# Semaphore waits in the expert (MoE) loop on the tensor, scalar and vector engines, and the synchronisation of the output accumulator

A Trainium2 kernel in raw Bass, reviewed for correctness before it was run.

## The reference

~~~python
import math
import jax, jax.numpy as jnp
from jax import lax
import numpy as np
D_MODEL = 1024
BATCH = 1
SEQ = 256
DEPTH = 2
BRANCH_WIDTH = 512
N_BRANCHES = 3
HEAD_DIM = 64
NSA_HEADS = BRANCH_WIDTH // HEAD_DIM
NSA_KV_GROUPS = 2
NSA_GROUP = NSA_HEADS // NSA_KV_GROUPS
NSA_WIDTH = NSA_HEADS * HEAD_DIM
CMP_LEN = 32
CMP_STRIDE = 16
SLC_BLOCK = 64
SLC_TOPN = 16
WINDOW = 512
CMP_HIDDEN = 256
Q_BLOCK = 128
CONV_WIDTH = BRANCH_WIDTH
CONV_K = 3
RET_HEADS = 4
RET_HEAD_DIM = BRANCH_WIDTH // RET_HEADS
RET_WIDTH = RET_HEADS * RET_HEAD_DIM
RET_CHUNK = 128
ROPE_BASE = 10000.0
D_FF = 3584
N_EXPERTS = 8
TOP_K = 2
N_DENSE = (DEPTH + 1) // 2
N_MOE = DEPTH // 2
LN_EPS = 1e-5
ALPHA = (2.0 * DEPTH) ** 0.25
BETA = (8.0 * DEPTH) ** -0.25
SPLIT_SIZES = (NSA_WIDTH, 6 * NSA_KV_GROUPS * HEAD_DIM, 3 * NSA_HEADS,
               CONV_WIDTH, CONV_WIDTH, CONV_WIDTH,
               RET_WIDTH, RET_WIDTH, RET_WIDTH, RET_WIDTH,
               N_BRANCHES * D_MODEL)
IN_COLS = sum(SPLIT_SIZES)
kernel_name = "hybrid_nsa_conv_retention_moe_deepnorm"
def split_points():
    pts, acc = [], 0
    for s in SPLIT_SIZES[:-1]:
        acc += s
        pts.append(acc)
    return pts
def layer_norm(x, g, b):
    xf = x.astype(jnp.float32)
    mu = xf.mean(-1, keepdims=True)
    var = jnp.square(xf - mu).mean(-1, keepdims=True)
    return ((xf - mu) * lax.rsqrt(var + LN_EPS)).astype(x.dtype) * g + b
def masked_softmax(s, mask):
    s = jnp.where(mask, s.astype(jnp.float32), -jnp.inf)
    m = jnp.max(s, axis=-1, keepdims=True)
    m = jnp.where(jnp.isfinite(m), m, 0.0)
    p = jnp.exp(s - m)
    return p / jnp.maximum(p.sum(-1, keepdims=True), 1e-30)
def nsa_compress(kv, pos, w1, b1, w2, b2):
    b, t, g, dh = kv.shape
    chunks = kv.reshape(b, t // CMP_STRIDE, CMP_STRIDE, g, dh)
    blocks = jnp.concatenate([chunks[:, :-1], chunks[:, 1:]], axis=2) + pos[:, None, :]
    nc = blocks.shape[1]
    flat = blocks.transpose(0, 1, 3, 2, 4).reshape(b, nc, g, CMP_LEN * dh)
    hid = jax.nn.gelu(flat @ w1 + b1)
    return hid @ w2 + b2
def nsa_attention(q, k_cmp, v_cmp, k_slc, v_slc, k_win, v_win, gates):
    b, t, h, dh = q.shape
    G, R = NSA_KV_GROUPS, NSA_GROUP
    qg = q.reshape(b, t, G, R, dh).transpose(0, 2, 3, 1, 4) * (dh ** -0.5)
    kc = k_cmp.transpose(0, 2, 1, 3)
    vc = v_cmp.transpose(0, 2, 1, 3)
    nc = kc.shape[2]
    n_sel = t // SLC_BLOCK
    topn = min(SLC_TOPN, n_sel)
    ratio = SLC_BLOCK // CMP_STRIDE
    ks = k_slc.transpose(0, 2, 1, 3).reshape(b, G, n_sel, SLC_BLOCK, dh)
    vs = v_slc.transpose(0, 2, 1, 3).reshape(b, G, n_sel, SLC_BLOCK, dh)
    pad_w = ((0, 0), (0, 0), (WINDOW, 0), (0, 0))
    kw = jnp.pad(k_win.transpose(0, 2, 1, 3), pad_w)
    vw = jnp.pad(v_win.transpose(0, 2, 1, 3), pad_w)
    cmp_end = jnp.arange(nc) * CMP_STRIDE + CMP_LEN - 1
    right_pad = ratio * (n_sel + 1) - 1 - nc
    b_idx = jnp.arange(b)[:, None, None, None]
    g_idx = jnp.arange(G)[None, :, None, None]
    j_blk = jnp.arange(n_sel)
    def block_fn(qb):
        q0 = qb * Q_BLOCK
        tq = q0 + jnp.arange(Q_BLOCK)
        qq = lax.dynamic_slice_in_dim(qg, q0, Q_BLOCK, axis=3)
        s_c = jnp.einsum('bgrqd,bgnd->bgrqn', qq, kc)
        p_c = masked_softmax(s_c, cmp_end[None, :] <= tq[:, None])
        o_c = jnp.einsum('bgrqn,bgnd->bgrqd', p_c.astype(vc.dtype), vc)
        p_grp = p_c.sum(axis=2)
        p_pad = jnp.pad(p_grp, ((0, 0), (0, 0), (0, 0), (1, right_pad)))
        P = p_pad.reshape(b, G, Q_BLOCK, n_sel + 1, ratio)
        score = (P[..., :n_sel, 0] + 2.0 * (P[..., :n_sel, 1] + P[..., :n_sel, 2] + P[..., :n_sel, 3])
                 + P[..., 1:, 0])
        cur = tq // SLC_BLOCK
        valid = j_blk[None, :] <= cur[:, None]
        forced = (j_blk[None, :] == 0) | (j_blk[None, :] == cur[:, None]) | (j_blk[None, :] == cur[:, None] - 1)
        score = jnp.where(forced, 1e9, score)
        score = jnp.where(valid, score, -1.0)
        _, idx = lax.top_k(score, topn)
        k_sel = ks[b_idx, g_idx, idx]
        v_sel = vs[b_idx, g_idx, idx]
        s_s = jnp.einsum('bgrqd,bgqnkd->bgrqnk', qq, k_sel).reshape(b, G, R, Q_BLOCK, -1)
        kpos_s = idx[..., None] * SLC_BLOCK + jnp.arange(SLC_BLOCK)
        m_s = (kpos_s <= tq[None, None, :, None, None]).reshape(b, G, 1, Q_BLOCK, -1)
        p_s = masked_softmax(s_s, m_s).reshape(b, G, R, Q_BLOCK, topn, SLC_BLOCK)
        o_s = jnp.einsum('bgrqnk,bgqnkd->bgrqd', p_s.astype(v_sel.dtype), v_sel)
        kwb = lax.dynamic_slice_in_dim(kw, q0, Q_BLOCK + WINDOW, axis=2)
        vwb = lax.dynamic_slice_in_dim(vw, q0, Q_BLOCK + WINDOW, axis=2)
        kpos_w = q0 - WINDOW + jnp.arange(Q_BLOCK + WINDOW)
        m_w = ((kpos_w[None, :] <= tq[:, None]) & (kpos_w[None, :] > tq[:, None] - WINDOW)
               & (kpos_w[None, :] >= 0))
        s_w = jnp.einsum('bgrqd,bgkd->bgrqk', qq, kwb)
        p_w = masked_softmax(s_w, m_w)
        o_w = jnp.einsum('bgrqk,bgkd->bgrqd', p_w.astype(vwb.dtype), vwb)
        return o_c, o_s, o_w
    o_c, o_s, o_w = lax.map(block_fn, jnp.arange(t // Q_BLOCK))
    def to_bthd(o):
        return o.transpose(1, 0, 4, 2, 3, 5).reshape(b, t, h, dh)
    y = gates[..., 0:1] * to_bthd(o_c) + gates[..., 1:2] * to_bthd(o_s) + gates[..., 2:3] * to_bthd(o_w)
    return y.reshape(b, t, h * dh)
def short_conv(bx, cx, hx, w_conv):
    u = cx * hx
    y = lax.conv_general_dilated(u, w_conv[:, None, :], window_strides=(1,), padding=((CONV_K - 1, 0),),
                                 dimension_numbers=('NWC', 'WIO', 'NWC'), feature_group_count=CONV_WIDTH)
    return bx * y
def rotary(x, pos):
    d = x.shape[-1]
    inv = ROPE_BASE ** (-jnp.arange(0, d, 2, dtype=jnp.float32) / d)
    ang = pos.astype(jnp.float32)[:, None] * inv[None, :]
    cos = jnp.cos(ang)[None, :, None, :].astype(x.dtype)
    sin = jnp.sin(ang)[None, :, None, :].astype(x.dtype)
    x1, x2 = x[..., : d // 2], x[..., d // 2:]
    return jnp.concatenate([x1 * cos - x2 * sin, x1 * sin + x2 * cos], axis=-1)
def retention(q, k, v):
    b, t, h, d = q.shape
    C = RET_CHUNK
    n = t // C
    log_g = jnp.log(1.0 - 2.0 ** (-5.0 - jnp.arange(h, dtype=jnp.float32)))
    idx = jnp.arange(C, dtype=jnp.float32)
    diff = idx[:, None] - idx[None, :]
    decay_in = jnp.where(diff >= 0, jnp.exp(log_g[:, None, None] * jnp.maximum(diff, 0.0)), 0.0)
    q_dec = jnp.exp(log_g[:, None] * (idx + 1.0))[None, :, :, None]
    k_dec = jnp.exp(log_g[:, None] * (C - 1.0 - idx))[None, :, :, None]
    chunk_dec = jnp.exp(log_g * C)[None, :, None, None]
    def chunks(a):
        return a.astype(jnp.float32).reshape(b, n, C, h, d).transpose(1, 0, 3, 2, 4)
    def step(state, inp):
        qi, ki, vi = inp
        inner = jnp.einsum('bhqd,bhkd->bhqk', qi, ki) * decay_in
        o = jnp.einsum('bhqk,bhkd->bhqd', inner, vi) + jnp.einsum('bhqd,bhde->bhqe', qi, state) * q_dec
        state = state * chunk_dec + jnp.einsum('bhkd,bhke->bhde', ki * k_dec, vi)
        return state, o
    state0 = jnp.zeros((b, h, d, d), jnp.float32)
    _, o = lax.scan(step, state0, (chunks(q), chunks(k), chunks(v)))
    return o.transpose(1, 0, 3, 2, 4).reshape(b, t, h, d).astype(q.dtype)
def group_norm(o, g, bias):
    of = o.astype(jnp.float32)
    mu = of.mean(-1, keepdims=True)
    var = jnp.square(of - mu).mean(-1, keepdims=True)
    y = ((of - mu) * lax.rsqrt(var + LN_EPS)).astype(o.dtype)
    return y.reshape(o.shape[0], o.shape[1], -1) * g + bias
def token_mixer(x, w_in, cmp_pos, cmp_w1, cmp_b1, cmp_w2, cmp_b2, conv_w, gn_g, gn_b, w_br, w_out):
    b, t, _ = x.shape
    hcat = x @ w_in
    (q, kv, ngate, cb, cc, ch, rq, rk, rv, rg, mgate) = jnp.split(hcat, split_points(), axis=-1)
    q = q.reshape(b, t, NSA_HEADS, HEAD_DIM)
    kv = kv.reshape(b, t, 3, 2, NSA_KV_GROUPS, HEAD_DIM)
    k_cmp = nsa_compress(kv[:, :, 0, 0], cmp_pos[0], cmp_w1[0], cmp_b1[0], cmp_w2[0], cmp_b2[0])
    v_cmp = nsa_compress(kv[:, :, 0, 1], cmp_pos[1], cmp_w1[1], cmp_b1[1], cmp_w2[1], cmp_b2[1])
    nsa_g = jax.nn.sigmoid(ngate).reshape(b, t, NSA_HEADS, 3)
    y_a = nsa_attention(q, k_cmp, v_cmp, kv[:, :, 1, 0], kv[:, :, 1, 1], kv[:, :, 2, 0], kv[:, :, 2, 1], nsa_g)
    y_b = short_conv(cb, cc, ch, conv_w)
    pos = jnp.arange(t)
    rq = rotary(rq.reshape(b, t, RET_HEADS, RET_HEAD_DIM), pos)
    rk = rotary(rk.reshape(b, t, RET_HEADS, RET_HEAD_DIM), pos) * (RET_HEAD_DIM ** -0.5)
    o_r = retention(rq, rk, rv.reshape(b, t, RET_HEADS, RET_HEAD_DIM))
    y_c = jax.nn.silu(rg) * group_norm(o_r, gn_g, gn_b)
    ys = jnp.stack([y_a, y_b, y_c], axis=2)
    proj = jnp.einsum('btcw,cwd->btcd', ys, w_br)
    gates = jax.nn.sigmoid(mgate).reshape(b, t, N_BRANCHES, D_MODEL)
    return jnp.sum(gates * proj, axis=2) @ w_out
def swiglu(x, w_gate, w_up, w_down):
    return (jax.nn.silu(x @ w_gate) * (x @ w_up)) @ w_down
def moe_swiglu(x, w_router, w_gate, w_up, w_down):
    logits = (x @ w_router).astype(jnp.float32)
    top_v, top_i = lax.top_k(logits, TOP_K)
    probs = jax.nn.softmax(top_v, axis=-1)
    combine = jnp.sum(jax.nn.one_hot(top_i, N_EXPERTS, dtype=jnp.float32) * probs[..., None], axis=-2)
    combine = combine.astype(x.dtype)
    out = jnp.zeros_like(x)
    for e in range(N_EXPERTS):
        out = out + combine[..., e:e + 1] * swiglu(x, w_gate[e], w_up[e], w_down[e])
    return out
def setup_inputs(seed: int = 0) -> dict:
    key = jax.random.key(seed)
    ks = jax.random.split(key, 24)
    f32 = jnp.float32
    def nrm(k, shape, scale):
        return jax.random.normal(k, shape, f32) * scale
    L = DEPTH
    return {
        "x": nrm(ks[0], (BATCH, SEQ, D_MODEL), 1.0),
        "w_in": nrm(ks[1], (L, D_MODEL, IN_COLS), D_MODEL ** -0.5),
        "cmp_pos": nrm(ks[2], (L, 2, CMP_LEN, HEAD_DIM), 0.1),
        "cmp_w1": nrm(ks[3], (L, 2, CMP_LEN * HEAD_DIM, CMP_HIDDEN), (CMP_LEN * HEAD_DIM) ** -0.5),
        "cmp_b1": nrm(ks[4], (L, 2, CMP_HIDDEN), 0.01),
        "cmp_w2": nrm(ks[5], (L, 2, CMP_HIDDEN, HEAD_DIM), CMP_HIDDEN ** -0.5),
        "cmp_b2": nrm(ks[6], (L, 2, HEAD_DIM), 0.01),
        "conv_w": nrm(ks[7], (L, CONV_K, CONV_WIDTH), CONV_K ** -0.5),
        "ret_gn_g": 1.0 + nrm(ks[8], (L, RET_WIDTH), 0.01),
        "ret_gn_b": nrm(ks[9], (L, RET_WIDTH), 0.01),
        "w_br": nrm(ks[10], (L, N_BRANCHES, BRANCH_WIDTH, D_MODEL), BETA * BRANCH_WIDTH ** -0.5),
        "w_out": nrm(ks[11], (L, D_MODEL, D_MODEL), BETA * D_MODEL ** -0.5),
        "ln1_g": 1.0 + nrm(ks[12], (L, D_MODEL), 0.01),
        "ln1_b": nrm(ks[13], (L, D_MODEL), 0.01),
        "ln2_g": 1.0 + nrm(ks[14], (L, D_MODEL), 0.01),
        "ln2_b": nrm(ks[15], (L, D_MODEL), 0.01),
        "ffn_gate": nrm(ks[16], (N_DENSE, D_MODEL, D_FF), D_MODEL ** -0.5),
        "ffn_up": nrm(ks[17], (N_DENSE, D_MODEL, D_FF), D_MODEL ** -0.5),
        "ffn_down": nrm(ks[18], (N_DENSE, D_FF, D_MODEL), BETA * D_FF ** -0.5),
        "moe_router": nrm(ks[19], (N_MOE, D_MODEL, N_EXPERTS), D_MODEL ** -0.5),
        "moe_gate": nrm(ks[20], (N_MOE, N_EXPERTS, D_MODEL, D_FF), D_MODEL ** -0.5),
        "moe_up": nrm(ks[21], (N_MOE, N_EXPERTS, D_MODEL, D_FF), D_MODEL ** -0.5),
        "moe_down": nrm(ks[22], (N_MOE, N_EXPERTS, D_FF, D_MODEL), BETA * D_FF ** -0.5),
    }
def reference(x, w_in, cmp_pos, cmp_w1, cmp_b1, cmp_w2, cmp_b2, conv_w, ret_gn_g, ret_gn_b, w_br, w_out,
              ln1_g, ln1_b, ln2_g, ln2_b, ffn_gate, ffn_up, ffn_down, moe_router, moe_gate, moe_up, moe_down):
    for l in range(DEPTH):
        m = token_mixer(x, w_in[l], cmp_pos[l], cmp_w1[l], cmp_b1[l], cmp_w2[l], cmp_b2[l], conv_w[l],
                        ret_gn_g[l], ret_gn_b[l], w_br[l], w_out[l])
        x = layer_norm(ALPHA * x + m, ln1_g[l], ln1_b[l])
        if l % 2 == 0:
            f = swiglu(x, ffn_gate[l // 2], ffn_up[l // 2], ffn_down[l // 2])
        else:
            f = moe_swiglu(x, moe_router[l // 2], moe_gate[l // 2], moe_up[l // 2], moe_down[l // 2])
        x = layer_norm(ALPHA * x + f, ln2_g[l], ln2_b[l])
    return x
_drawn_inputs = setup_inputs
def setup_inputs(seed=0):
    import zlib
    import numpy as np
    out = dict(_drawn_inputs(seed))
    spreads = {}
    factors = {'cmp_pos': 8.0,
     'cmp_b1': 41.564,
     'cmp_b2': 37.054,
     'ret_gn_g': 34.754,
     'ret_gn_b': 33.178,
     'ln1_g': 2.925,
     'ln2_g': 3.163,
     'ln2_b': 2.989,
     'ln1_b': 4.248}
    for name, (base, spread) in spreads.items():
        noise = np.random.default_rng([zlib.crc32(name.encode()), seed]).standard_normal(out[name].shape)
        drawn = base * np.exp(spread * noise) if base else spread * noise
        out[name] = __import__('jax').numpy.asarray(drawn.astype(out[name].dtype))
    for name, factor in factors.items():
        out[name] = (out[name] * factor).astype(out[name].dtype)
    return out
~~~

## The kernel before

This version passed the check below.

Parts that the change does not touch are left out, as marked.

~~~python
from contextlib import ExitStack
import numpy as np
import concourse.bass as bass
from concourse import mybir
F32 = mybir.dt.float32
F32R = mybir.dt.float32r
BF16 = mybir.dt.bfloat16
I32 = mybir.dt.int32
U32 = mybir.dt.uint32
ALU = mybir.AluOpType
ACT = mybir.ActivationFunctionType
AX_X = mybir.AxisListType.X
P = 128
D = 1024
T = 256
TT = T // P
L = 2
DK = D // P
WB = 512
DH = 64
NH = WB // DH
NG = 2
NR = NH // NG
CL, CS = 32, 16
NC = T // CS - 1
CH = 256
RH = 4
RD = WB // RH
FF = 3584
NB = FF // 512
NE = 8
NX = (2 * T) // (P + 1)
NI = NE + NX
EPS = 1e-5
ALPHA = (2.0 * L) ** 0.25
NEG = -1e30
assert T // 64 <= 16 and T <= 512
SUB = 2048
MIX = 46
FFN = 6 * NB
LAYER = MIX + FFN
MOE0 = LAYER + MIX
RING = 3
NTILES = (MOE0 + NE * FFN) // 2
ITEM_TILES = FFN // 2
PA = (0, 1)
SB = 2
TB = 4
YB = 6
MB = 7
ZM = 79
NORM_BANKS = (0, 1, 6, 7)
SCATTER = (MB, TB, TB + 1, YB)
UNITS = (["act"] * 2 + ["dve"] + ["act"] + ["dve"] + ["act"] + ["act"] * 2 + ["dve"] * 2 + ["dve"] * 2
         + ["dve"] * 4 + ["act"] * 2 + ["act"] * 2 + (["act"] * 2 + ["dve"] * 2) * 6)
NU = len(UNITS)
U_CONV_C, U_CONV_H, U_CONV_B, U_RQ, U_RK, U_RV, U_RG, U_BR = 6, 8, 10, 12, 14, 16, 18, 20
STEPS = []
for _qt in range(TT):
    STEPS += [("full", _qt, 0, 0), ("cmp", _qt, None, None), ("full", _qt, 0, 1), ("full", _qt, 1, 0),
              ("full", _qt, 1, 1)]
NS = len(STEPS)
STEP0 = 11
RET0 = STEP0 + 2 * NS + 1
GROUP_ENDS = [j for j, s in enumerate(STEPS) if s[0] == "full" and s[3] == 1]
BRANCH0 = 24
OUT0 = 42
FIRST_BRANCH, MID_BRANCH, LAST_BRANCH = 0, 1, 2
C_ID, C_DEC, C_COS, C_SIN, C_IOTA, C_IOTA8, C_TRI8, C_VALID = 0, 128, 1152, 1408, 1664, 1792, 1800, 1864
C_ONES = C_VALID + TT * NC
C_W = C_ONES + NC
B_ID, B_MASK, B_CMP, B_LT, B_ONE = 0, 128, 384, 384 + TT * NC, 512 + TT * NC
B_W = B_ONE + 128
S_POS, S_B1, S_W2K, S_W2V, S_B2K, S_CONV, S_GNG, S_GNB, S_B2V = 0, 256, 260, 516, 644, 645, 657, 661, 665
S_W = S_B2V + DH
# ... lines 76 to 90 left out
def trunk(nc, wstream, x, consts, constb, small, ln, router, out):
    with ExitStack() as ctx:
        def sb(name, shape, dt=F32):
            return ctx.enter_context(nc.sbuf_tensor(name, shape, dt))
        def sem(name):
            return ctx.enter_context(nc.semaphore(name))
# ... lines 97 to 103 left out
        X = sb("X", [P, TT, D])
# ... lines 105 to 108 left out
        V = sb("V", [P, 2, TT, P])
# ... lines 110 to 118 left out
        G = sb("G", [P, 4, T])
# ... lines 120 to 142 left out
        PS = ctx.enter_context(nc.psum_tensor("PS", [P, 8, 512], F32))
# ... lines 144 to 168 left out
        pickwT = rv[:, 1, 0:T]
        acc = merged[:, :, :].rearrange("p a t -> p (a t)").rearrange("p (t d) -> p t d", t=TT)
        xe_hi = xT_hi[:, :, 0:P]
        xe_lo = xT_lo[:, :, 0:P]
# ... lines 173 to 202 left out
        router_exp, router_exped = sem("router_exp"), sem("router_exped")
        pick_rdy, pickw_rdy, gather_ps, xe_hi_rdy, xe_rdy, wt_ps, wt_rdy = (
            sem(n) for n in ("pick_rdy", "pickw_rdy", "gather_ps", "xe_hi_rdy", "xe_rdy", "wt_ps", "wt_rdy"))
        esilu_rdy, ehid_rdy, et_ps, ehT_hi, ehT_rdy, y_rdy, scat_ps, acc_rdy = (
            sem(n) for n in ("esilu_rdy", "ehid_rdy", "et_ps", "ehT_hi", "ehT_rdy", "y_rdy", "scat_ps", "acc_rdy"))
        act_chain, dve_chain = sem("act_chain"), sem("dve_chain")
        def wait_landed(eng, sub):
# ... lines 210 to 215 left out
        def _(sp):
# ... lines 217 to 230 left out
            with sp.If(extra > 0):
                with sp.Fori(0, extra) as i:
                    e = sp.value_load(table[0:1, bass.ds(i, 1)], min_val=0, max_val=NE - 1)
                    with sp.Fori(0, ITEM_TILES // RING) as b:
                        for c in range(RING):
                            t = e * ITEM_TILES + b * RING + (MOE0 // 2 + c)
                            tile((NTILES + c) % RING, wstream[bass.ds(t, 1)].rearrange("a p c -> (a p) c"),
                                 i * ITEM_TILES + b * RING + (NTILES + c))
# ... lines 239 to 241 left out
        def _(pe):
# ... lines 243 to 494 left out
            def dense():
                f0 = MIX
                def up(b, s, which, first=False):
                    banks = (0, 1) if which == "gate" else (6, 7)
                    for n in range(2):
# ... lines 500 to 516 left out
                pe.wait_ge(xT_rdy, TT * 2 * 2)
                up(0, f0, "gate", True)
                up(0, f0 + 2, "up", True)
                up(1, f0 + 4, "gate")
                down(0, f0 + 6, True, False)
                with pe.Fori(1, NB - 1) as b:
                    s = b * 6 + (f0 + 2)
                    up(b, s, "up")
                    up(b + 1, s + 2, "gate")
                    down(b, s + 4, False, False)
                b = NB - 1
                up(b, f0 + 2 + 6 * b, "up")
                down(b, f0 + 4 + 6 * b, False, True)
            def router_logits():
                pe.wait_ge(xT_rdy, TT * 2 * 4)
                pe.wait_ge(wr_rdy, 1)
                for k in range(DK):
                    mm(PS[:, 0, 0:T], wr_hi[:, k, :], xT_hi[:, k, :], start=(k == 0), stop=False)
                    mm(PS[:, 0, 0:T], wr_hi[:, k, :], xT_lo[:, k, :], start=False, stop=False)
                    last = mm(PS[:, 0, 0:T], wr_lo[:, k, :], xT_hi[:, k, :], start=False, stop=(k == DK - 1))
                last.then_inc(log_ps, 1)
                pe.wait_ge(logT_rdy, 1)
                for t in range(TT):
                    last = nc.tensor.transpose(PS[:, 1, t * NE:(t + 1) * NE], logT[:, t * P:(t + 1) * P],
                                               ident[0:NE, 0:NE])
                last.then_inc(log2_ps, 1)
                pe.wait_ge(cnt_in, 1)
                m = [chosen_b[:, t, :] for t in range(TT)]
                mm(PS[:, 0, 0:NE], before, m[0], start=True, stop=True)
                mm(PS[:, 0, NE:2 * NE], before, m[1], start=True, stop=False)
                mm(PS[:, 0, NE:2 * NE], ones, m[0], start=False, stop=True)
                mm(PS[:, 0, 2 * NE:3 * NE], ones, m[0], start=True, stop=False)
                mm(PS[:, 0, 2 * NE:3 * NE], ones, m[1], start=False, stop=True).then_inc(cnt_ps, 1)
            def gather(i):
                pe.wait_ge(pick_rdy, i + 1)
                for k in range(DK):
                    for t in range(TT):
                        last = mm(PS[:, TB + k // 4, (k % 4) * P:(k % 4 + 1) * P], X[:, t, k * P:(k + 1) * P],
                                  pick[:, t, :], start=(t == 0), stop=(t == TT - 1))
                    if k % 4 == 3:
                        last.then_inc(gather_ps, 1)
            def experts():
                pe.wait_ge(table_rdy, 1)
                n_items = pe.value_load(table[0:1, NX + 1:NX + 2], min_val=NE, max_val=NI)
                gather(0)
                def lhs_x(k, t):
                    return xe_hi[:, k, :], xe_lo[:, k, :]
                def lhs_h(k, t):
                    return hT_hi[:, k * P:(k + 1) * P], hT_lo[:, k * P:(k + 1) * P]
                def up_half(s, at, bank, n):
                    sub_ready(s)
                    tm_block([(bank, 0, 0)], at % RING, lhs_x, range(4 * n, 4 * n + 4), 512, n == 0,
                             n == 1).then_inc(sub_used, 1)
                def hidden_transposes(n):
                    pe.wait_ge(ehid_rdy, n + 1)
                    for c in range(4):
                        last = nc.tensor.transpose(PS[:, YB, c * P:(c + 1) * P], hidden_e[:, c * P:(c + 1) * P], ident)
                    last.then_inc(et_ps, 1)
                def up(n, s, at):
                    pe.wait_ge(ehid_rdy, n)
                    for h in range(2):
                        up_half(s + h, at + h, 1, h)
                def down(n, s, at, first, final):
                    pe.wait_ge(ehT_rdy, n + 1)
                    for h in range(2):
                        sub_ready(s + h)
                        tm_block([(SB + c, 0, 512 * c) for c in range(2)], (at + h) % RING, lhs_h,
                                 (2 * h, 2 * h + 1), 1024, first and h == 0, final and h == 1).then_inc(sub_used, 1)
                def body(n, s, at, first=False):
                    up(n, s, at)
                    pe.wait_ge(esilu_rdy, n + 1)
                    up_half(s + 2, at + 2, 0, 0)
                    hidden_transposes(n)
                    up_half(s + 3, at + 3, 0, 1)
                    down(n, s + 4, at + 4, first, False)
                with pe.Fori(0, n_items) as i:
                    s0 = i * FFN + MOE0
                    pe.wait_ge(xe_rdy, i * 2 + 2)
                    pe.wait_ge(esilu_rdy, i * NB)
                    up_half(s0, MOE0, 0, 0)
                    up_half(s0 + 1, MOE0 + 1, 0, 1)
                    pe.wait_ge(pickw_rdy, i + 1)
                    pe.wait_ge(acc_rdy, i * 4)
                    for t in range(TT):
                        last = nc.tensor.transpose(PS[:, MB, t * P:(t + 1) * P], pickw[:, t, :], ident)
                    last.then_inc(wt_ps, 1)
                    body(i * NB, s0 + 2, MOE0 + 2, True)
                    with pe.Fori(1, NB - 1) as b:
                        body(i * NB + b, s0 + b * 6 + 2, MOE0 + 2)
                    n = i * NB + (NB - 1)
                    up(n, s0 + (FFN - 4), MOE0 + 2)
                    gather(i + 1)
                    hidden_transposes(n)
                    down(n, s0 + (FFN - 2), MOE0 + 4, False, True)
                    pe.wait_ge(wt_rdy, i + 1)
                    pe.wait_ge(y_rdy, i + 1)
                    for n in range(4):
                        t, c = divmod(n, 2)
                        mm(PS[:, SCATTER[n], :], pickwT[:, t * P:(t + 1) * P],
                           y_e[:, c * 512:(c + 1) * 512], start=True, stop=True).then_inc(scat_ps, 1)
            pe.wait_ge(const_in, 16 * 3)
            pe.wait_ge(const_rdy, 2)
            to_features(0)
            mixer(0)
            to_features(1)
            dense()
            to_features(2)
            mixer(1)
            to_features(3)
            router_logits()
            experts()
        @block.scalar
        def _(act):
            activate = nc.scalar.activation
            chain = Chain(act, act_chain)
            def split(at, k=0):
                if at % 2 == 0:
                    act.wait_ge(landed[at // 2 % RING], (k + (at // 6 + 1)) * 16)
                if at >= RING:
                    act.wait_ge(sub_used, k * 6 + (at - RING + 1))
                activate(w_hi[:, at % RING], raw_half(at // 2 % RING, at % 2), ACT.Copy).then_inc(hi_done, 1)
            def norm(n):
                if n:
                    act.wait_ge(var_rdy, n)
                    activate(rstd[:, 0:TT], mv[:, 0:TT, 1], ACT.Sqrt, bias=eps[:, :]).then_inc(std_rdy, 1)
                if n < 4:
                    for b in range(4):
                        act.wait_ge(norm_ps, 4 * n + b + 1)
                        t, c = divmod(b, 2)
                        activate(xT_hi[:, 4 * c:4 * c + 4, t * P:(t + 1) * P],
                                 PS[:, NORM_BANKS[b], :].rearrange("p (k t) -> p k t", k=4),
                                 ACT.Copy).then_inc(xT_hi_rdy, 1)
            def load_norm(n):
# ... lines 650 to 773 left out
                        activate(rstd[:, 0:8], mv[:, 0:8, 1], ACT.Sqrt, bias=eps[:, :]).then_inc(gstd_rdy, 1)
                    if s == RET0 + 2:
                        act.wait_ge(yC_rdy, l + 1)
                        activate(act_hi[:, 0:4], bufC[:, :, :], ACT.Copy).then_inc(yC_hi, 1)
            def dense():
                f0 = MIX
                def silu_half(b, s, n, first=False):
                    act.wait_ge(sub_used, s + 1)
                    if not first:
                        act.wait_ge(hid_ff, b * 2 + (n - 1))
                    activate(silu[:, 2 * n:2 * n + 2], PS[:, n, :].rearrange("p (c t) -> p c t", c=2),
                             ACT.Silu).then_inc(silu_rdy, 1)
                def hidden_half(b, n):
                    act.wait_ge(hid_ff, b * 2 + (n + 1))
                    activate(act_hi[:, 2 * n:2 * n + 2], hidden[:, 2 * n:2 * n + 2], ACT.Copy).then_inc(hT_hi_rdy, 1)
                def body(b, k, at):
                    for c in range(6):
                        if c < 2:
                            hidden_half(b, c)
                        elif c < 4:
                            silu_half(b + 1, k * 6 + (at + c), c - 2)
                        split(at + c + RING, k)
                for n in range(2):
                    silu_half(0, f0 + n, n, True)
                    split(f0 + n + RING)
                body(0, 0, f0 + 2)
                with act.Fori(1, NB - 1) as b:
                    body(b, b - 1, f0 + 8)
                for c in range(4):
                    if c < 2:
                        hidden_half(NB - 1, c)
                    split(f0 + FFN - 4 + c + RING)
            def experts():
                act.wait_ge(table_rdy, 1)
                n_items = act.value_load(table[0:1, NX + 1:NX + 2], min_val=NE, max_val=NI)
                def gather(i):
                    for c in range(2):
                        act.wait_ge(gather_ps, i * 2 + (c + 1))
                        activate(xe_hi[:, 4 * c:4 * c + 4, :], PS[:, TB + c, :].rearrange("p (k t) -> p k t", k=4),
                                 ACT.Copy).then_inc(xe_hi_rdy, 1)
                def silu_block(n, s):
                    act.wait_ge(sub_used, s + 1)
                    act.wait_ge(ehid_rdy, n)
                    activate(silu_e, PS[:, 0, :], ACT.Silu).then_inc(esilu_rdy, 1)
                def hidden_block(n):
                    act.wait_ge(et_ps, n + 1)
                    activate(hT_hi, PS[:, YB, :], ACT.Copy).then_inc(ehT_hi, 1)
                def body(n, k, s):
                    for c in range(6):
                        if c == 3:
                            hidden_block(n)
                            silu_block(n + 1, s + c)
                        split(MOE0 + 2 + c + RING, k)
                gather(0)
                with act.Fori(0, n_items) as i:
                    s0 = i * FFN + MOE0
                    split(MOE0 + RING, i * NB)
                    silu_block(i * NB, s0 + 1)
                    split(MOE0 + 1 + RING, i * NB)
                    act.wait_ge(wt_ps, i + 1)
                    activate(pickwT, PS[:, MB, 0:T], ACT.Copy).then_inc(wt_rdy, 1)
                    body(i * NB, i * NB, s0 + 2)
                    with act.Fori(1, NB - 1) as b:
                        body(i * NB + b, i * NB + b, s0 + b * 6 + 2)
                    k = i * NB + (NB - 1)
                    split(MOE0 + 2 + RING, k)
                    split(MOE0 + 3 + RING, k)
                    gather(i + 1)
                    hidden_block(k)
                    split(MOE0 + 4 + RING, k)
                    split(MOE0 + 5 + RING, k)
                    act.wait_ge(sub_used, s0 + FFN)
                    activate(y_e, PS[:, SB:SB + 2, :].rearrange("p a c -> p (a c)"), ACT.Copy).then_inc(y_rdy, 1)
            act.dma_start(X[:, :, :], x.rearrange("(t p) d -> p t d", p=P)).then_inc(x_in, 16)
            act.dma_start(cst[:, :], consts).then_inc(const_in, 16)
            act.dma_start(cstf, constb).then_inc(const_in, 16)
            act.dma_start(sm[:, :, :], small.rearrange("l p c -> p l c")).then_inc(const_in, 16)
            for s in range(RING):
                split(s)
            act.wait_ge(const_rdy, 1)
            norm(0)
            mixer(0)
            norm(1)
            act.wait_ge(norm_rdy, TT)
            load_norm(2)
# ... lines 859 to 878 left out
        def _(dve):
# ... lines 880 to 885 left out
            def norm(n):
                if n:
                    if n < 4:
                        dve.wait_ge(sub_used, (MIX, LAYER, MOE0)[n - 1])
                        for t in range(TT):
                            for c in range(2):
                                o = X[:, t, c * 512:(c + 1) * 512]
                                last = v.scalar_tensor_tensor(o, o, ALPHA, PS[:, SB + 2 * t + c, :], ALU.mult, ALU.add)
                        chain.link(last)
                        src = X
                    else:
                        src = acc
                    for t in range(TT):
                        for c in range(2):
# ... lines 900 to 912 left out
                if n < 4:
                    for b in range(4):
                        t, c = divmod(b, 2)
                        dve.wait_ge(xT_hi_rdy, 4 * n + b + 1)
                        at = (slice(None), slice(4 * c, 4 * c + 4), slice(t * P, (t + 1) * P))
                        v.tensor_tensor(xT_lo[at], PS[:, NORM_BANKS[b], :].rearrange("p (k t) -> p k t", k=4),
                                        xT_hi[at], ALU.subtract).then_inc(xT_rdy, 1)
            def mixer(l):
# ... lines 921 to 923 left out
                def conv(k):
                    for c in range(4):
                        w = sm[:, l, S_CONV + 4 * k + c:S_CONV + 4 * k + c + 1]
                        if k == 2:
                            last = v.tensor_scalar(bufC[:, c, :], bufB[:, c, 2:T + 2], w, None, ALU.mult)
                        else:
                            last = v.scalar_tensor_tensor(bufC[:, c, :], bufB[:, c, k:T + k], w, bufC[:, c, :],
# ... lines 931 to 1015 left out
                def maxima(j):
# ... lines 1017 to 1029 left out
                    chain.link(v.reduce_max(stat[:, 0:NR], s, AX_X))
                    v.tensor_scalar(stat[:, 8:8 + NR], stat[:, 0:NR], -DH ** -0.5, None,
                                    ALU.mult).then_inc(max_rdy, 1)
                def normalise(j):
# ... lines 1034 to 1038 left out
                    if kind == "cmp":
                        w = valid[:, qt, :].unsqueeze(1).broadcast_to([P, NH, NC])
                        chain.link(v.tensor_tensor(cprob[:, :, :], cprob[:, :, :], w, ALU.mult))
                        chain.link(v.reduce_sum(stat[:, 24:24 + NH], cprob[:, :, :], AX_X))
                        chain.link(v.tensor_scalar(stat[:, 24:24 + NH], stat[:, 24:24 + NH], 1e-30, None, ALU.max))
                        chain.link(v.reciprocal(stat[:, 32:32 + NH], stat[:, 24:24 + NH]))
                        chain.link(v.tensor_tensor(stat[:, 40:40 + NH].rearrange("p (b i) -> p b i", b=2),
# ... lines 1046 to 1068 left out
                def drain_group(j):
                    kind, qt, g, a = STEPS[j]
                    dve.wait_ge(yA_hi, len(GROUP_ENDS) * l + GROUP_ENDS.index(j) + 1)
                    at = (slice(None), slice(4 + 2 * g, 6 + 2 * g), slice(qt * P, (qt + 1) * P))
                    v.tensor_tensor(act_lo[at], PS[:, YB, 0:2 * P].rearrange("p (c t) -> p c t", c=2), act_hi[at],
                                    ALU.subtract).then_inc(yA_lo, 1)
# ... lines 1075 to 1110 left out
                for s in range(MIX):
# ... lines 1112 to 1119 left out
                    if s == 9:
                        dve.wait_ge(w2_ps, l + 1)
                        v.tensor_scalar(kcT[:, :, :].rearrange("p g n -> p (g n)"), PS[:, MB, 0:NG * NC],
                                        sm[:, l, S_B2K:S_B2K + 1], None, ALU.add)
                        v.tensor_copy(Vc[:, :, :].rearrange("p g c -> p (g c)"),
                                      PS[0:NC, MB, 64:64 + NG * DH]).then_inc(kc_rdy, 1)
# ... lines 1126 to 1135 left out
                                normalise(j)
                    if s == RET0 - 1:
                        decayed(0)
                        decayed(1)
                    if s == RET0:
                        decayed(2)
                        decayed(3)
                    if s == RET0 + 1:
                        group_norm()
                    if s == RET0 + 2:
                        retained()
            def dense():
                f0 = MIX
                def hidden_half(b, s, n):
                    dve.wait_ge(sub_used, s + 1)
                    dve.wait_ge(silu_rdy, b * 2 + (n + 1))
                    v.tensor_tensor(hidden[:, 2 * n:2 * n + 2], PS[:, 6 + n, :].rearrange("p (c t) -> p c t", c=2),
                                    silu[:, 2 * n:2 * n + 2], ALU.mult).then_inc(hid_ff, 1)
                    dve.wait_ge(hT_hi_rdy, b * 2 + (n + 1))
                    v.tensor_tensor(act_lo[:, 2 * n:2 * n + 2], hidden[:, 2 * n:2 * n + 2], act_hi[:, 2 * n:2 * n + 2],
                                    ALU.subtract).then_inc(hT_rdy, 1)
                def body(b, k, at):
                    for c in range(6):
                        if c < 2:
                            hidden_half(b, k * 6 + (at + c), c)
                        split(at + c + RING, k)
                split(f0 + RING)
                split(f0 + 1 + RING)
                body(0, 0, f0 + 2)
                with dve.Fori(1, NB - 1) as b:
                    body(b, b - 1, f0 + 8)
                for c in range(4):
                    if c < 2:
                        hidden_half(NB - 1, f0 + FFN - 4 + c, c)
                    split(f0 + FFN - 4 + c + RING)
            def routing():
                def at(a, n, k):
                    return route[:, a:a + n * k].rearrange("p (n k) -> p n k", n=n)
                lg, mx, ix, m1, m2, ch = (at(16 * n, TT, NE) for n in range(6))
                link = chain.link
                dve.wait_ge(wr_hi_rdy, 1)
                v.tensor_tensor(wr_lo, wr, wr_hi, ALU.subtract).then_inc(wr_rdy, 1)
                link(v.tensor_scalar(acc, X[:, :, :], ALPHA, None, ALU.mult))
                link(v.memset(items[:, :, NI, :], -1.0))
                dve.wait_ge(log2_ps, 1)
                link(v.tensor_copy(lg, PS[:, 1, 0:TT * NE].rearrange("p (n k) -> p n k", n=TT)))
                for t in range(TT):
                    last = v.max(mx[:, t, :], lg[:, t, :])
                link(last)
                for t in range(TT):
                    last = v.max_index(idx8[:, t, :], mx[:, t, :], lg[:, t, :])
                link(last)
                link(v.tensor_copy(ix, idx8[:, :, :]))
                io = iota8.unsqueeze(1).broadcast_to([P, TT, NE])
                def wide(a):
                    return a.broadcast_to([P, TT, NE])
                v.tensor_tensor(m1, io, wide(ix[:, :, 0:1]), ALU.is_equal)
                link(v.tensor_tensor(m2, io, wide(ix[:, :, 1:2]), ALU.is_equal))
                v.tensor_tensor(chosen_b[:, :, :], m1, m2, ALU.add).then_inc(cnt_in, 1)
                v.tensor_tensor(ch, m1, m2, ALU.add)
                v.tensor_tensor(route[:, 98:100], mx[:, :, 1], mx[:, :, 0], ALU.subtract).then_inc(router_exp, 1)
                dve.wait_ge(router_exped, 1)
                e, s, p1, p2 = (route[:, a:a + 2] for a in (96, 100, 102, 104))
                link(v.tensor_scalar(s, e, 1.0, None, ALU.add))
                link(v.reciprocal(p1, s))
                link(v.tensor_tensor(p2, e, p1, ALU.mult))
                w1, w2 = at(112, TT, NE), at(128, TT, NE)
                v.tensor_tensor(w1, m1, wide(p1.unsqueeze(2)), ALU.mult)
                link(v.tensor_tensor(w2, m2, wide(p2.unsqueeze(2)), ALU.mult))
                pos, wgt = items[:, :, 0:NE, 0], items[:, :, 0:NE, 1]
                v.tensor_tensor(wgt, w1, w2, ALU.add)
                dve.wait_ge(cnt_ps, 1)
                po = at(144, TT, NE)
                link(v.scalar_tensor_tensor(po, PS[:, 0, 0:TT * NE].rearrange("p (n k) -> p n k", n=TT), 1.0, ch,
                                            ALU.add, ALU.mult))
                link(v.tensor_scalar(pos, po, -1.0, None, ALU.add))
                over, rank, sel, pr = route[:, 160:168], route[:, 168:176], route[:, 176:184], at(192, NE, NE)
                link(v.tensor_scalar(over, PS[:, 0, 2 * NE:3 * NE], float(P), None, ALU.is_gt))
                link(v.tensor_tensor(pr, tri8, over.unsqueeze(1).broadcast_to([P, NE, NE]), ALU.mult))
                link(v.reduce_sum(rank, pr, AX_X))
                count = route[:, 184:185]
                link(v.reduce_sum(count, over, AX_X))
                past = at(256, TT, NE)
                link(v.tensor_scalar(past, pos, float(1 - P), None, ALU.add))
                for j in range(NX):
                    r = route[:, 272 + 16 * j:288 + 16 * j]
                    link(v.scalar_tensor_tensor(sel, rank, float(j), over, ALU.is_equal, ALU.mult))
                    s2 = sel.unsqueeze(1).broadcast_to([P, TT, NE])
                    link(v.tensor_tensor(r[:, 8:16], sel, iota8, ALU.mult))
                    link(v.reduce_sum(r[:, 0:1], r[:, 8:16], AX_X))
                    link(v.tensor_tensor(w1, past, s2, ALU.mult))
                    link(v.reduce_sum(r[:, 2:4], w1, AX_X))
                    v.tensor_scalar(items[:, :, NE + j, 0], r[:, 2:4], -1.0, None, ALU.add)
                    link(v.tensor_tensor(w2, wgt, s2, ALU.mult))
                    link(v.reduce_sum(r[:, 4:6], w2, AX_X))
                    v.tensor_copy(items[:, :, NE + j, 1], r[:, 4:6])
                    link(v.tensor_copy(table[0:1, j:j + 1], r[0:1, 0:1]))
                v.tensor_copy(table[0:1, NX:NX + 1], count[0:1, :])
                v.tensor_scalar(table[0:1, NX + 1:NX + 2], count[0:1, :], float(NE), None,
                                ALU.add).then_inc(table_rdy, 1)
                dve.wait_ge(table_rdy, 1)
            def experts():
                n_items = dve.value_load(table[0:1, NX + 1:NX + 2], min_val=NE, max_val=NI)
                def picks(i):
                    for t in range(TT):
                        last = v.tensor_scalar(pick[:, t, :], iota, items[:, t, bass.ds(i, 1), 0], None, ALU.is_equal)
                    last.then_inc(pick_rdy, 1)
                def gather(i):
                    for c in range(2):
                        dve.wait_ge(xe_hi_rdy, i * 2 + (c + 1))
                        v.tensor_tensor(xe_lo[:, 4 * c:4 * c + 4, :], PS[:, TB + c, :].rearrange("p (k t) -> p k t", k=4),
                                        xe_hi[:, 4 * c:4 * c + 4, :], ALU.subtract).then_inc(xe_rdy, 1)
                def hidden_block(n, s):
                    dve.wait_ge(sub_used, s + 1)
                    dve.wait_ge(esilu_rdy, n + 1)
                    dve.wait_ge(et_ps, n)
                    v.tensor_tensor(hidden_e, PS[:, 1, :], silu_e, ALU.mult).then_inc(ehid_rdy, 1)
                def lower(n):
                    dve.wait_ge(ehT_hi, n + 1)
                    v.tensor_tensor(hT_lo, PS[:, YB, :], hT_hi, ALU.subtract).then_inc(ehT_rdy, 1)
                def body(n, k, s):
                    for c in range(6):
                        if c == 1:
                            hidden_block(n, s + 1)
                        if c == 3:
                            lower(n)
                        split(MOE0 + 2 + c + RING, k)
                picks(0)
                gather(0)
                with dve.Fori(0, n_items) as i:
                    s0 = i * FFN + MOE0
                    dve.wait_ge(wt_ps, i)
                    for t in range(TT):
                        last = v.tensor_scalar(pickw[:, t, :], iota, items[:, t, bass.ds(i, 1), 0],
                                               items[:, t, bass.ds(i, 1), 1], ALU.is_equal, ALU.mult)
                    last.then_inc(pickw_rdy, 1)
                    dve.wait_ge(gather_ps, i * 2 + 2)
                    picks(i + 1)
                    split(MOE0 + RING, i * NB)
                    split(MOE0 + 1 + RING, i * NB)
                    body(i * NB, i * NB, s0 + 2)
                    with dve.Fori(1, NB - 1) as b:
                        body(i * NB + b, i * NB + b, s0 + b * 6 + 2)
                    k = i * NB + (NB - 1)
                    split(MOE0 + 2 + RING, k)
                    hidden_block(k, s0 + (FFN - 3))
                    split(MOE0 + 3 + RING, k)
                    gather(i + 1)
                    lower(k)
                    split(MOE0 + 4 + RING, k)
                    split(MOE0 + 5 + RING, k)
                    for n in range(4):
                        t, c = divmod(n, 2)
                        dve.wait_ge(scat_ps, i * 4 + (n + 1))
                        o = acc[:, t, c * 512:(c + 1) * 512]
                        if n == 0:
                            dve.wait_ge(acc_rdy, i * 4)
                        v.tensor_tensor(o, o, PS[:, SCATTER[n], :], ALU.add).then_inc(acc_rdy, 1)
                dve.wait_ge(acc_rdy, n_items * 4)
            v.memset(bufB[:, :, 0:2], 0.0)
            v.memset(eps[:, :], EPS).then_inc(const_rdy, 1)
            dve.wait_ge(const_in, 48)
            v.tensor_copy(cb[:, :], cstf).then_inc(const_rdy, 1)
            for s in range(RING):
                split(s)
            norm(0)
            mixer(0)
            norm(1)
            dense()
            norm(2)
            mixer(1)
            norm(3)
            routing()
            experts()
            norm(4)
def host_layout(a):
    def rows(w, k):
        return w.reshape(k, P, -1).transpose(1, 0, 2)
    def cut(w, k):
        w = rows(w, k)
        n = w.shape[2] // 256
        return w.reshape(P, k, n, 256).transpose(2, 0, 1, 3).reshape(n, P, SUB)
    subs = []
    for l in range(L):
        w = a["w_in"][l]
        q, kv, ng, rest = w[:, :512], w[:, 512:1280], w[:, 1280:1304], w[:, 1304:]
        ngp = np.zeros((D, 256), np.float32)
        ngp[:, :24] = ng
        conv_b, conv_c, conv_h = rest[:, :512], rest[:, 512:1024], rest[:, 1024:1536]
        ret, mg = rest[:, 1536:3584], rest[:, 3584:].reshape(D, 3, D)
        first = list(cut(np.concatenate([q, kv, ngp], 1), DK))
        subs += first[:4]
        for kv_ in range(2):
            w1 = a["cmp_w1"][l, kv_].reshape(16, P, CH)
            for h in range(2):
                subs.append(w1[8 * h:8 * h + 8].transpose(1, 0, 2).reshape(P, SUB))
        subs += first[4:]
        subs += list(cut(np.concatenate([conv_c, conv_h, conv_b, ret], 1), DK))
        for b in (1, 0, 2):
            g = cut(mg[:, b], DK)
            br = [rows(a["w_br"][l, b][:, c * 512:(c + 1) * 512], 4).reshape(P, SUB) for c in range(2)]
# ... lines 1337 to 1340 left out
        if l == 0:
            gate, up, down = a["ffn_gate"][0], a["ffn_up"][0], a["ffn_down"][0]
            g, u = cut(gate, DK), cut(up, DK)
            d = down.reshape(2 * NB, 2, P, D).transpose(0, 2, 1, 3).reshape(2 * NB, P, SUB)
            subs += [g[0], g[1]]
# ... lines 1346 to 1352 left out
    stream[:len(head)] = head
    assert len(head) == MOE0 // 2
    t = len(head)
    def wide(w):
# ... lines 1357 to 1392 left out
def constants():
# ... lines 1394 to 1396 left out
    for h in range(RH):
        log_g = np.log(1.0 - 2.0 ** (-5.0 - h))
        d = i[None, :] - i[:, None]
        at = C_DEC + 256 * h
        c[:, at:at + P] = np.where(d >= 0, np.exp(log_g * np.maximum(d, 0)), 0) * RD ** -0.5
        c[:, at + P:at + 2 * P] = np.exp(log_g * (d + P)) * RD ** -0.5
    inv = (10000.0 ** (-np.arange(0, RD, 2, dtype=np.float32) / RD)).astype(np.float32)
    ang = inv[:, None] * np.arange(T, dtype=np.float32)[None, :]
    c[:, C_COS:C_COS + T] = np.tile(np.cos(ang), (2, 1))
    c[:, C_SIN:C_SIN + T] = np.concatenate([np.sin(ang), -np.sin(ang)])
# ... lines 1407 to 1409 left out
    q = np.arange(T).reshape(TT, P).T
    ok = q[:, :, None] >= (np.arange(NC) * CS + CL - 1)[None, None, :]
    c[:, C_VALID:C_VALID + TT * NC] = ok.reshape(P, -1)
    c[:, C_ONES:C_ONES + NC] = 1
    b = np.zeros((P, B_W), np.float32)
    b[:, B_ID:B_ID + P] = np.eye(P)
    b[:, B_MASK + P:B_MASK + 2 * P] = np.where(i[None, :] <= i[:, None], 0, NEG)
    b[:, B_CMP:B_CMP + TT * NC] = np.where(ok, 0, NEG).reshape(P, -1)
    b[:, B_LT:B_LT + P] = i[:, None] < i[None, :]
    b[:, B_ONE:B_ONE + P] = 1
    return c, b
def kernel(**inputs):
# ... lines 1422 to 1430 left out
    aps = [nc.dram_tensor(n, v.shape, F32, kind="ExternalInput").ap() for n, v in arrays.items()]
    out = nc.dram_tensor("out", (T, D), F32, kind="ExternalOutput").ap()
# ... lines 1433 to 1436 left out
~~~

## The change

The expert loop carried several waits whose condition another wait had already established, either on the same engine or through a chain of engines. The change drops those waits from the tensor, scalar and vector streams so that each sequencer does less per block and per item. It also takes the initial scaling of `acc` out of the vector engine's serial chain. That write now counts as the first increment of `acc_rdy`, and every `acc_rdy` threshold rises by one.

~~~diff
--- before.py
+++ after.py
@@ -571,10 +571,9 @@
                     pe.wait_ge(ehid_rdy, n + 1)
                     for c in range(4):
                         last = nc.tensor.transpose(PS[:, YB, c * P:(c + 1) * P], hidden_e[:, c * P:(c + 1) * P], ident)
                     last.then_inc(et_ps, 1)
-                def up(n, s, at):
-                    pe.wait_ge(ehid_rdy, n)
+                def up(s, at):
                     for h in range(2):
                         up_half(s + h, at + h, 1, h)
                 def down(n, s, at, first, final):
                     pe.wait_ge(ehT_rdy, n + 1)
@@ -582,30 +581,29 @@
                         sub_ready(s + h)
                         tm_block([(SB + c, 0, 512 * c) for c in range(2)], (at + h) % RING, lhs_h,
                                  (2 * h, 2 * h + 1), 1024, first and h == 0, final and h == 1).then_inc(sub_used, 1)
                 def body(n, s, at, first=False):
-                    up(n, s, at)
+                    up(s, at)
                     pe.wait_ge(esilu_rdy, n + 1)
                     up_half(s + 2, at + 2, 0, 0)
                     hidden_transposes(n)
                     up_half(s + 3, at + 3, 0, 1)
                     down(n, s + 4, at + 4, first, False)
                 with pe.Fori(0, n_items) as i:
                     s0 = i * FFN + MOE0
                     pe.wait_ge(xe_rdy, i * 2 + 2)
-                    pe.wait_ge(esilu_rdy, i * NB)
                     up_half(s0, MOE0, 0, 0)
                     up_half(s0 + 1, MOE0 + 1, 0, 1)
                     pe.wait_ge(pickw_rdy, i + 1)
-                    pe.wait_ge(acc_rdy, i * 4)
+                    pe.wait_ge(acc_rdy, i * 4 + 1)
                     for t in range(TT):
                         last = nc.tensor.transpose(PS[:, MB, t * P:(t + 1) * P], pickw[:, t, :], ident)
                     last.then_inc(wt_ps, 1)
                     body(i * NB, s0 + 2, MOE0 + 2, True)
                     with pe.Fori(1, NB - 1) as b:
                         body(i * NB + b, s0 + b * 6 + 2, MOE0 + 2)
                     n = i * NB + (NB - 1)
-                    up(n, s0 + (FFN - 4), MOE0 + 2)
+                    up(s0 + (FFN - 4), MOE0 + 2)
                     gather(i + 1)
                     hidden_transposes(n)
                     down(n, s0 + (FFN - 2), MOE0 + 4, False, True)
                     pe.wait_ge(wt_rdy, i + 1)
@@ -812,9 +810,8 @@
                         activate(xe_hi[:, 4 * c:4 * c + 4, :], PS[:, TB + c, :].rearrange("p (k t) -> p k t", k=4),
                                  ACT.Copy).then_inc(xe_hi_rdy, 1)
                 def silu_block(n, s):
                     act.wait_ge(sub_used, s + 1)
-                    act.wait_ge(ehid_rdy, n)
                     activate(silu_e, PS[:, 0, :], ACT.Silu).then_inc(esilu_rdy, 1)
                 def hidden_block(n):
                     act.wait_ge(et_ps, n + 1)
                     activate(hT_hi, PS[:, YB, :], ACT.Copy).then_inc(ehT_hi, 1)
@@ -1174,9 +1171,9 @@
                 lg, mx, ix, m1, m2, ch = (at(16 * n, TT, NE) for n in range(6))
                 link = chain.link
                 dve.wait_ge(wr_hi_rdy, 1)
                 v.tensor_tensor(wr_lo, wr, wr_hi, ALU.subtract).then_inc(wr_rdy, 1)
-                link(v.tensor_scalar(acc, X[:, :, :], ALPHA, None, ALU.mult))
+                v.tensor_scalar(acc, X[:, :, :], ALPHA, None, ALU.mult).then_inc(acc_rdy, 1)
                 link(v.memset(items[:, :, NI, :], -1.0))
                 dve.wait_ge(log2_ps, 1)
                 link(v.tensor_copy(lg, PS[:, 1, 0:TT * NE].rearrange("p (n k) -> p n k", n=TT)))
                 for t in range(TT):
@@ -1247,9 +1244,8 @@
                                         xe_hi[:, 4 * c:4 * c + 4, :], ALU.subtract).then_inc(xe_rdy, 1)
                 def hidden_block(n, s):
                     dve.wait_ge(sub_used, s + 1)
                     dve.wait_ge(esilu_rdy, n + 1)
-                    dve.wait_ge(et_ps, n)
                     v.tensor_tensor(hidden_e, PS[:, 1, :], silu_e, ALU.mult).then_inc(ehid_rdy, 1)
                 def lower(n):
                     dve.wait_ge(ehT_hi, n + 1)
                     v.tensor_tensor(hT_lo, PS[:, YB, :], hT_hi, ALU.subtract).then_inc(ehT_rdy, 1)
@@ -1263,9 +1259,8 @@
                 picks(0)
                 gather(0)
                 with dve.Fori(0, n_items) as i:
                     s0 = i * FFN + MOE0
-                    dve.wait_ge(wt_ps, i)
                     for t in range(TT):
                         last = v.tensor_scalar(pickw[:, t, :], iota, items[:, t, bass.ds(i, 1), 0],
                                                items[:, t, bass.ds(i, 1), 1], ALU.is_equal, ALU.mult)
                     last.then_inc(pickw_rdy, 1)
@@ -1288,11 +1283,11 @@
                         t, c = divmod(n, 2)
                         dve.wait_ge(scat_ps, i * 4 + (n + 1))
                         o = acc[:, t, c * 512:(c + 1) * 512]
                         if n == 0:
-                            dve.wait_ge(acc_rdy, i * 4)
+                            dve.wait_ge(acc_rdy, i * 4 + 1)
                         v.tensor_tensor(o, o, PS[:, SCATTER[n], :], ALU.add).then_inc(acc_rdy, 1)
-                dve.wait_ge(acc_rdy, n_items * 4)
+                dve.wait_ge(acc_rdy, n_items * 4 + 1)
             v.memset(bufB[:, :, 0:2], 0.0)
             v.memset(eps[:, :], EPS).then_inc(const_rdy, 1)
             dve.wait_ge(const_in, 48)
             v.tensor_copy(cb[:, :], cstf).then_inc(const_rdy, 1)
~~~

## The check

The check is the build for the chip, then a run in the instruction-level simulator with its race detector on. The run must end, and the outputs must be finite and agree with the reference within bounds. The ways it can end:

A. it passes
B. a data race: two accesses to the same memory (SBUF, PSUM or DRAM) that nothing orders, a PSUM bank conflict among them
C. a semaphore race: a wait that different increments can meet, or an increment or clear that is not ordered with a wait and can change what the wait sees
D. deadlock or hang: instructions wait on each other for ever, whether the build finds the cycle, the simulator stops, or the run times out
E. NaN or inf turns up in an output or on the way
F. wrong values: finite, but they differ from the reference by more than the check allows
G. a read of memory that was never written or still holds another tile's data, or an access out of bounds
H. the build refuses the kernel: no space, an operand or instruction that the hardware rules do not allow, or a check of the builder such as low-precision accumulation
I. the chip stops the program with an error

## The review, before the run

Each dropped wait is safe only if another wait implies it, so each was traced with NB = 7. Item i covers blocks n = 7i to 7i+6.

**PE, bank 1 (`up` without `ehid_rdy >= n`).** DVE `hidden_block(n-1)` reads bank 1 and raises `ehid_rdy` to n. PE already ran `hidden_transposes(n-1)`, which waits `pe.wait_ge(ehid_rdy, n + 1)` with its own n, the same value. This holds for `body`, for the last block (the loop ends at b = 5, the last block is 6) and across items. Safe.

**PE, bank 0 (no `esilu_rdy >= i * NB`).** The last reader is ACT `silu_block(7i-1)`. The last block of an item has no direct `esilu_rdy` wait on PE, so the proof is indirect. DVE `hidden_block(7i-1)` waits `esilu_rdy >= 7i` and then raises `ehid_rdy` to 7i. PE waits for that in `hidden_transposes(7i-1)` before the next item. For i = 0 the old wait was for zero. The router's reads of banks 0 and 1 finish before `table_rdy`. Safe.

**ACT, `silu_e` (no `ehid_rdy >= n`).** DVE `hidden_block(n-1)` reads `silu_e`. ACT always runs `hidden_block(n-1)` before `silu_block(n)`, in `body` at c == 3 and across items through `hidden_block(k)`. That call waits `et_ps >= n`. PE raises `et_ps` to n only after waiting `ehid_rdy >= n`. Safe.

**DVE, `hidden_e` (no `et_ps >= n`).** PE transposes n-1 read it. DVE `lower(n-1)` precedes `hidden_block(n)` and waits `ehT_hi >= n`. ACT raises that after `et_ps >= n`. The last block and the next item follow the same order. Safe.

**DVE, `pickw` (no `wt_ps >= i`).** PE transposes of item i-1 read it. At the end of item i-1 DVE waits `scat_ps >= 4i`. Those scatters follow the transposes on PE and also wait `wt_rdy >= i`, which ACT raises after `wt_ps >= i`. Safe.

**`acc_rdy` counts.** One increment comes from routing and four from each item. At the start of item i the total is 4i+1, which matches PE's `i * 4 + 1` and DVE's wait at n == 0. The final `n_items * 4 + 1` matches too. All increments are on DVE, and PE cannot pass early: 4i+1 needs all four additions of item i-1. Banks MB, TB, TB+1 and YB are therefore drained before they are rewritten. For i = 0 the value 1 arrives from routing before DVE enters `experts()`, so there is no cycle.

**`acc` without `chain.link`.** This place deserves the least trust, because a same-engine dependency lost its immediate wait. The next DVE instruction is the linked memset of `items[:, :, NI, :]`, which touches neither `acc` nor `X`. No shown routing instruction reads `acc` or writes `X`. The first read of `acc` is the first addition, behind `acc_rdy >= 1`. `norm(4)` is behind the final wait. PE reads `X` in `gather`, which is read against read. The hidden `Chain` class appears to count at build time, so one link fewer shifts later values consistently.

**Transitive ordering.** The earlier version already leaned on it: `hT_lo` is protected from `down(n-1)` only through `et_ps`, ACT and `ehT_hi`. The detector accepted that.

**Signatures and expressions.** Both expert callers of `up` use the new form, and `dense()` has its own `up`. Thresholds such as `i * 4 + 1` have the form of the existing `i * 2 + 2`. The unused `n` in `silu_block` is harmless.

**Numerics, shapes, uninitialised reads.** No operand, dtype or shape changed, and `acc` is still fully written before it is read. What remains is an `acc_rdy` use or buffer alias in omitted lines.

A 93%, B 3%, C 1%, D 1%, E 0.3%, F 0.7%, G 0.3%, H 0.5%, I 0.2%.

Forecast: A.

## The result

The version passed the check.

## Which parts matter

Each of these was run through the same check:

- the change without its part at lines 1178 to 1251 (from `link(v.tensor_scalar(acc, X[:, :, :], ALPHA, None, ALU.mult))`) of the kernel before: deadlocked ("DeadlockException: Deadlock detected! / simulate(): machine quiescent with 11 timeline(s) still parked — deadlock: /   core 0 I-5915: parked on DeviceAcquire { device: Engine { engine: PE, component: WAIT_STAGE }, role: OTHER, parts: DeviceParts { mask: 65535, mode: 0 } }")
- the change without its part at lines 1267 to 1294 (from `dve.wait_ge(wt_ps, i)`) of the kernel before: failed with a data race ("RaceCondition: Single-core race (core 0) / READ(merged) without proper synchronization with prior op WRITE(merged) which is DVE instruction #1176, but this READ is only synchronized with DVE instructions through #1175. / Prior Instruction I-8733 : DVE TensorTensor wait:S[scat_ps]>=R[DVE_tmp_8730] out=[dt.float32@merged_set+1536:[[2048, 128], [1, 512]]] in=[dt.float32@merged_set+1536:[[2048, 128], [1, 512]], dt.float32@PS_set+3072:[[4096, 128], [1, 512]]] op=AluOpType.add  update:S[acc_rdy]++1")

## Why

The change does two things. It drops waits that other waits already imply, and it turns the scaling of `acc` into the first count of `acc_rdy`.

**Counts of `acc_rdy`.** Routing now adds one, with `.then_inc(acc_rdy, 1)` on the scaling, and each item adds four. At the start of item i the total is 4i+1, which matches `pe.wait_ge(acc_rdy, i * 4 + 1)`, `dve.wait_ge(acc_rdy, i * 4 + 1)` and `dve.wait_ge(acc_rdy, n_items * 4 + 1)`. Two runs show that increment and thresholds must move together.

- Increment left out, thresholds raised: the run deadlocked, with a timeline parked on PE's wait stage. In code order, PE reaches its `acc_rdy` wait of item 0 before the transposes into `MB`, and long before its scatters. DVE's first increment would come from the additions at the end of item 0. Those wait for `scat_ps`, which only the later scatters raise. PE waits for DVE and DVE for PE. DVE's own wait for 1 at `n == 0` would block it as well. The tool does not name the semaphore; this follows from the code. The same part also held the removal of `dve.wait_ge(et_ps, n)`. Keeping that wait cannot cause the cycle, since the version before had it and passed.
- Increment kept, DVE thresholds left at `i * 4` and `n_items * 4`: the run failed with a data race. The same part also kept `dve.wait_ge(wt_ps, i)`, and an extra wait cannot take an order away. The final wait is then met one increment early. The unordered write is at `merged_set+1536`, which is t = 1, c = 1, and reads `PS_set+3072`, which is bank 6, `YB`. That is the addition n = 3. The report does not name the reader. The code points to `norm(4)`, which has `src = acc`, a view of `merged`. DVE's program order did not satisfy the detector.

**The scaling without `link`.** The first read of `acc` is the addition at `n == 0`, behind a wait for 1 in item 0. The linked `memset` that follows touches neither `acc` nor `X`. No run isolates the lost link.

**PSUM bank 1.** PE rewrites it in `up` for block n. DVE's last read, in `hidden_block(n-1)`, raises `ehid_rdy` to n. PE waited for that value in `hidden_transposes(n-1)`.

**PSUM bank 0 across items.** DVE's last hidden block of an item waits for that item's last `esilu_rdy` before it raises `ehid_rdy`. PE waits for `ehid_rdy` in the transposes of the item's last block, so ACT has finished reading bank 0.

**`silu_e`, `hidden_e`, `pickw`.**
- `silu_e`: ACT runs `hidden_block(n-1)` first, which waits for `et_ps`. PE raises `et_ps` only after `ehid_rdy`, so DVE has read `silu_e`.
- `hidden_e`: DVE runs `lower(n-1)` first, which waits for `ehT_hi`. ACT raises that after `et_ps`.
- `pickw`: DVE ends each item behind `scat_ps`. The scatters follow PE's transposes of `pickw` and wait for `wt_rdy`, which ACT raises after `wt_ps`.

A slip of dropping one link of these chains, for example the wait in `hidden_transposes`, would leave the transposes' read of `hidden_e` unordered (not run).

**Not settled.** No run puts a dropped wait back on its own or takes a supporting wait away. Those arguments rest on the code and on the whole version passing. The number of items actually run, between NE = 8 and NI = 11, is not shown.

## On a chip

No run on a chip is shown. The Trainium skill, "VectorE: DVE Perf Modes", reports stale reads on trn2 when one Vector instruction reads what the previous one wrote with no semaphore between them; in `norm(4)` three other Vector instructions come between the last addition and the one that reads what it wrote, so that report does not show that the last wait on `acc_rdy` matters there. How the chained waits behave at hardware timing, and whether they gain any time, is shown by nothing here.

## The review in hindsight

The review was right. Two steps decided it. One was replacing each dropped wait by a named chain of waits with equal values, block by block and across items. The other was the count: "At the start of item i the total is 4i+1", checked against all three thresholds, including the final one.

Both runs with a part left out bear on that count. Its sentence "For i = 0 the value 1 arrives from routing before DVE enters `experts()`, so there is no cycle" names the increment whose absence deadlocked. Its "The final `n_items * 4 + 1` matches too" names the threshold whose old value fits the reported race.

It gave the least trust to the scaling that lost its `link`. No run isolates that point, so the choice was neither confirmed nor refuted. One side remark is too strong: it says that `hT_lo` is protected from `down(n-1)` only through `et_ps`, ACT and `ehT_hi`, but DVE's `hidden_block(n)`, which runs before `lower(n)`, also waits for a `sub_used` count that PE reaches after `down(n-1)`. The chains traced for the dropped waits do not depend on that remark.

## What to carry to other kernels

When a semaphore gains an increment at its start, raise every threshold on every engine in the same change. A threshold raised without the increment deadlocked here, and one left low let a read race with the last write. Include the final wait before a buffer's next reader even when writer and reader share an engine: the detector rejected an uncovered vector-engine write to `acc`, and the Trainium skill, "VectorE: DVE Perf Modes", reports stale reads on the chip when the reading Vector instruction directly follows the writing one. Before dropping a wait, write down the chain of remaining waits that reaches the same value, including the last block of a loop and the first of the next item.
